# A change to a kernel

A Trainium2 kernel in raw Bass. Each change is traced through the code before it is run; then its result is given, and at the end why.

## The inputs

From the reference program:

~~~python
D_MODEL = 1024
BATCH = 1
SEQ = 512
DEPTH = 2
MLA_HEADS = 8
MLA_Q_LORA = 256
MLA_KV_LORA = 128
MLA_NOPE = 64
MLA_ROPE = 32
MLA_V = 64
SWA_HEADS = 8
SWA_KV_HEADS = 2
SWA_HEAD_DIM = 64
SWA_WINDOW = 128
SB_HEADS = 8
SB_HEAD_DIM = 64
D_FF = 4 * D_MODEL
BLOCK = 128
ROPE_THETA = 10000.0
EPS = 1e-6
N_BRANCHES = 3
MIX_A = MLA_HEADS * MLA_V
MIX_B = SWA_HEADS * SWA_HEAD_DIM
MIX_C = SB_HEADS * SB_HEAD_DIM
SPLIT_SIZES = (
    MLA_Q_LORA, MLA_KV_LORA, MLA_ROPE,
    SWA_HEADS * SWA_HEAD_DIM, SWA_KV_HEADS * SWA_HEAD_DIM, SWA_KV_HEADS * SWA_HEAD_DIM,
    SB_HEADS * SB_HEAD_DIM, SB_HEADS * SB_HEAD_DIM, SB_HEADS * SB_HEAD_DIM,
    N_BRANCHES * D_MODEL,
)
IN_WIDTH = sum(SPLIT_SIZES)
SPLIT_POINTS = [int(v) for v in np.cumsum(SPLIT_SIZES)[:-1]]
kernel_name = "hybrid_mla_swa_sinks_stickbreak_gated"
_drawn_inputs = setup_inputs
def setup_inputs(seed: int = 0) -> dict:
    key = jax.random.key(seed)
    ks = jax.random.split(key, 24)
    f32 = jnp.float32
    def dense(k, fan_in, fan_out):
        return jax.random.normal(k, (DEPTH, fan_in, fan_out), f32) * fan_in ** -0.5
    def gain(k, n):
        return 1.0 + 0.05 * jax.random.normal(k, (DEPTH, n), f32)
    x = jax.random.normal(ks[0], (BATCH, SEQ, D_MODEL), f32)
    start = jax.random.randint(ks[1], (BATCH, 1), 0, 1024, dtype=jnp.int32)
    positions = start + jnp.arange(SEQ, dtype=jnp.int32)[None, :]
    return {
        "x": x,
        "positions": positions,
        "g_mix_pre": gain(ks[2], D_MODEL),
        "w_in": dense(ks[3], D_MODEL, IN_WIDTH),
        "b_gate": 0.02 * jax.random.normal(ks[4], (DEPTH, N_BRANCHES * D_MODEL), f32),
        "g_q_lat": gain(ks[5], MLA_Q_LORA),
        "g_kv_lat": gain(ks[6], MLA_KV_LORA),
        "w_uq": dense(ks[7], MLA_Q_LORA, MLA_HEADS * (MLA_NOPE + MLA_ROPE)),
        "w_ukv": dense(ks[8], MLA_KV_LORA, MLA_HEADS * (MLA_NOPE + MLA_V)),
        "swa_sinks": 0.5 * jax.random.normal(ks[9], (DEPTH, SWA_HEADS), f32),
        "w_o_mla": dense(ks[10], MIX_A, D_MODEL),
        "w_o_swa": dense(ks[11], MIX_B, D_MODEL),
        "w_o_sb": dense(ks[12], MIX_C, D_MODEL),
        "w_out": dense(ks[13], D_MODEL, D_MODEL),
        "g_mix_post": gain(ks[14], D_MODEL),
        "g_mlp_pre": gain(ks[15], D_MODEL),
        "w_up": dense(ks[16], D_MODEL, D_FF),
        "w_down": dense(ks[17], D_FF, D_MODEL),
        "g_mlp_post": gain(ks[18], D_MODEL),
    }
def setup_inputs(seed=0):
    import zlib
    import numpy as np
    out = dict(_drawn_inputs(seed))
    spreads = {}
    factors = {'b_gate': 7.508, 'g_q_lat': 5.988, 'g_kv_lat': 3.084, 'swa_sinks': 7.632}
    for name, (base, spread) in spreads.items():
        noise = np.random.default_rng([zlib.crc32(name.encode()), seed]).standard_normal(out[name].shape)
        drawn = base * np.exp(spread * noise) if base else spread * noise
        out[name] = __import__('jax').numpy.asarray(drawn.astype(out[name].dtype))
    for name, factor in factors.items():
        out[name] = (out[name] * factor).astype(out[name].dtype)
    return out
~~~

## The kernel

This version passes the check below. Parts that the changes do not touch are left out, as marked.

~~~python
from contextlib import ExitStack
import concourse.bass as bass
import numpy as np
from concourse import mybir
ALU = mybir.AluOpType
ACT = mybir.ActivationFunctionType
F32 = mybir.dt.float32
F32R = mybir.dt.float32r
I32 = mybir.dt.int32
P = 128
DEPTH, D, SEQ = 2, 1024, 512
HEADS, HEAD = 8, 64
ROPE_DIM, Q_LORA, KV_LORA = 32, 256, 128
D_FF = 4096
# ... lines 15 to 18 left out
KT = D // P
NB = SEQ // P
PAIRS = HEADS // 2
CH = KT * P
GROUPS = D_FF // D
RING = 4
HALF = 5
ALL, HALF_A, HALF_B = slice(0, SEQ), slice(0, SEQ // 2), slice(SEQ // 2, SEQ)
HALVES = (HALF_A, HALF_B)
def order():
# ... lines 29 to 47 left out
    for p in range(PAIRS):
        more = p + 1 < PAIRS
        seq += own("stick", p + 1, 0) if more else own("gate", 2, 0)
        seq += turned("stick", 0, 2) if p == 0 else []
        seq += own("stick", p + 1, 1) if more else own("gate", 2, 1)
        seq += (own("stick_vt", p + 1) if more else own("gate", 2, 2)) + own("gate", 1, 2 * p)
        seq += (turned("stick", p + 1, 2) if more else own("gate", 2, 3)) + own("gate", 1, 2 * p + 1)
# ... lines 55 to 57 left out
    def halved(*name):
        return [e for t in range(HALF) for e in own(*name, t)] \
            + [((*name, t, h), (*name, t)) for h in range(2) for t in range(HALF, KT)]
    seq += halved("out")
    seq += [e for t in range(KT) for e in own("up", 0, t)]
    for g in range(GROUPS):
        if g + 1 < GROUPS:
            seq += [e for t in range(KT) for e in own("up", g + 1, t)]
        seq += [e for t in range(KT) for e in own("down", g, t)] if g + 1 < GROUPS else halved("down", g)
    return seq
ORDER = order()
T = {tile: k for k, (tile, _) in enumerate(ORDER)}
TILES = len(T)
C = {}
for _, _chunk in ORDER:
    if _chunk and _chunk not in C:
# ... lines 74 to 79 stand in the diff
FIRST = [(0, 1), (1, 2), (2, 4), (4, 8)]
APART = [("mla_k", 0)] + [("mla_v", j) for j in range(NB - 1)]
G = {tile: k for k, tile in enumerate(tile for tile in T if tile not in SIDE + APART)}
V_PRE, V_GATE, V_Q, V_KV, V_POST, V_MPRE, V_MPOST, V_SINK = 0, 8, 32, 34, 35, 43, 51, 59
VECS = V_SINK + HEADS
# ... lines 85 to 101 left out
POST, MPRE, MPOST = range(3)
# ... lines 103 to 110 left out
        self.sem, self.per, self.now = sem, per, now
    def __call__(self, n):
        return self.sem, self.per * self.now[0] + n
def trunk(nc, A_x, A_pos, A_w, A_vec, A_const, A_trig, A_first, out):
    x_spill = nc.dram_tensor("x_spill", (P, KT, SEQ), F32).ap()
    now = [0]
    with ExitStack() as ctx:
        at = [nc.sbuf_base + (-nc.sbuf_base) % 32]
        def place(name, shape, dt, offset=None):
            size = int(np.prod(shape[1:])) * 4
            if offset is None:
                offset = at[0]
                at[0] += size + (-size) % 32
            return nc.alloc_sbuf_tensor_at(name, shape, dt, offset=offset)
        def sem(name):
            return ctx.enter_context(nc.semaphore(name))
        h_hi, h_lo = (place(n, [P, KT, SEQ], F32R) for n in ("h_hi", "h_lo"))
        ring = at[0]
        raw = place("raw", [P, RING, CH], F32)
        w_lo = place("w_lo", [P, RING, CH], F32R, ring)
        w_hi = place("w_hi", [P, RING, CH], F32R)
# ... lines 132 to 134 left out
        vec_all = place("vec_all", [P, DEPTH * VECS], F32)
# ... lines 136 to 138 left out
        b_less = place("b_less", [P, DEPTH * KT], F32)
        def vec(i, rows=slice(0, P), layer=None):
            col = (now[0] if layer is None else layer) * VECS + i
            return vec_all[rows, col:col + 1]
        def less_b(i):
            col = now[0] * KT + i
            return b_less[:, col:col + 1]
        r1 = at[0]
# ... lines 147 to 152 stand in the diff
        y = place("y", [P, KT, SEQ], F32, r1 + 32768)
        r2 = at[0]
        at[0] += 36864
        x_home = at[0]
        x = place("x", [P, KT, SEQ], F32)
# ... lines 158 to 220 left out
        ra = place("ra", [P, SEQ], F32, r1 + 16384 + 6144)
        rb = place("rb", [P, SEQ], F32, r1 + 16384 + 8192)
        rp_hi = place("rp_hi", [P, SEQ], F32R, r1 + 16384 + 10240)
        rp_lo = place("rp_lo", [P, SEQ], F32R, r1 + 16384 + 12288)
        tables = [place(f"tt{i}", [P, SEQ], F32, r1 + 16384 + (10240, 12288, 2048)[i]) for i in range(3)]
        cos_r, sin_r = cf[:, 1, :], cf[:, 2, :]
        COS, SIN, QPE = (tab[:, i, :] for i in range(3))
        mqf = place("mqf", [P, SEQ], F32, r1 + 16384 + 14336)
# ... lines 229 to 239 left out
        ones_set, warmed = sem("ones_set"), sem("array_warmed")
        const_set = sem("const_set")
        angle_set = sem("angle_set")
        stored = sem("stored")
# ... lines 244 to 249 stand in the diff
        whi = signal("w_hi_ready", CHUNKS)
        wlo = signal("w_lo_ready", CHUNKS)
        full = signal("tile_full", TILES)
        side_free = signal("side_free", 2)
# ... lines 254 to 267 left out
        hlo = signal("h_lo_ready", 32)
        scaled_y = signal("scaled_y", 32)
        res = signal("residual", 32)
# ... lines 271 to 343 left out
        def cols_of(t, h):
            return HALVES[h] if t >= HALF else ALL
        def square_of(j, t, h):
            return (t, ALL) if j == MPRE else (t + h * (KT - HALF), cols_of(t, h))
# ... lines 348 to 351 left out
        def slot(name):
            if name in SIDE:
                return 2, 2 * now[0] + SIDE.index(name)
# ... lines 355 to 363 left out
            return (bank[5], bank[7], pv_bank, tile_bank(("mla_v", NB - 1)))[j]
        def freed(name):
            b, n = slot(name)
            return (free + [side_free.sem])[b], n + 1
# ... lines 368 to 374 stand in the diff
        def vt_at(p):
            return vt[1][:, :] if p else cf[:, 0, :]
        def gated_at(b, t):
            return gate2[:, t, :] if b == 2 and t < 4 else gate[:, t % 2, :]
# ... lines 379 to 382 left out
        with nc.Block() as block:
            @block.sync
            def _(sp):
                sp.dma_start(vec_all[:, :], A_vec).then_inc(vec_loaded, 16)
                for t in range(KT):
                    sp.dma_start(x[:, t, :], A_x[:, t, :]).then_inc(x_loaded[t], 16)
                for gc in range(3, DEPTH * CHUNKS):
# ... lines 390 to 398 stand in the diff
                        if t == 0:
                            sp.wait_ge(*full(T["o", 1, KT - 1] + 1))
# ... lines 401 to 408 stand in the diff
                    sp.dma_start(out[:, t, HALF_A], x[:, t, HALF_A]).then_inc(stored, 16)
                for t in range(KT):
                    sp.wait_ge(*res(3 * KT + t + 1))
                    sp.dma_start(out[:, t, HALF_B], x[:, t, HALF_B]).then_inc(stored, 16)
                sp.wait_ge(stored, 2 * 16 * KT)
            @block.tensor
            def _(pe):
                def three(o, pairs, start=True, last=True, mm=None):
                    n = len(pairs)
                    for i, ((a, al), (b, bl)) in enumerate(pairs):
                        for j, (s, m) in enumerate(((a, b), (a, bl), (al, b))):
# ... lines 420 to 424 left out
                def column_sums(to, parts):
                    for i, part in enumerate(parts):
# ... lines 427 to 432 left out
                def norm_sum(j, h=0):
                    e, cols = square_of(j, KT - 1, h)
                    pe.wait_ge(*summed(SUMMED_AT[j] + gathered(e - 1)))
                    pe.matmul(sum_bank(h)[:, cols], cst[:, ONE, :].bitcast(F32), acc[:, cols], start=True, stop=False)
                    pe.wait_ge(*squared(SQUARED_AT[j] + e + 1))
                    pe.matmul(sum_bank(h)[:, cols], cst[:, ONE, :].bitcast(F32), sq[:, e % 2, cols], start=False, stop=True)\
                      .then_inc(sum_all.sem, 1)
                def keep_warm(n):
                    for _ in range(n):
                        pe.matmul(bank[2][:, :], cst[:, ONE, :], cst[:, 0:4, :], start=True, stop=True,
                                  skip_group_check=True)
                def take_bank(name):
# ... lines 445 to 454 stand in the diff
                    take_bank(name)
                    for t in range(KT):
                        if ready:
                            pe.wait_ge(*ready[0](ready[1] + t + 1))
# ... lines 459 to 462 left out
                    mm.then_inc(full.sem, 1)
                def halved(name, hi, lo, j, ready=None):
                    for t, h, one in tiles_of(*name):
                        tile(one, hi, lo, ready if t == 0 else None,
                             (lambda: norm_sum(j)) if (t, h) == (HALF, 1) else None, cols_of(t, h))
                def three_halves(names, ready, j):
                    def piece(name, t, h):
                        cols = HALVES[h]
# ... lines 471 to 500 stand in the diff
                        if t in (0, 1, 2, 4):
                            pe.wait_ge(first_lo, (0, 1, 2, 4).index(t) + 1)
                        for name in names:
                            mm = three(tile_bank(name)[:, :], [(weight(C[name], t), (h_hi[:, t, :], h_lo[:, t, :]))],
                                       start=t == 0, last=t == KT - 1)
                            if t == KT - 1:
                                mm.then_inc(full.sem, 1)
                def turn(name, of_name, src):
                    pe.wait_ge(*freed(of_name))
                    take_bank(name)
                    for j in range(NB):
                        tok = slice(j * P, (j + 1) * P)
                        mm = pe.matmul(tile_bank(name)[:, tok], src[:, tok], cst[:, IDENT, :].bitcast(F32), start=j == 0,
                                       stop=True, skip_group_check=True)
                    mm.then_inc(full.sem, 1)
                def out_tile(b, t):
                    c, name = C["o", b, t // 2], ("o", b, t)
                    pe.wait_ge(*wlo(c + 1))
                    take_bank(name)
                    three(tile_bank(name)[:, :], [(weight(c, 4 * (t % 2) + q), (o_hi[b % 2][:, q, :], o_lo[b % 2][:, q, :]))
                                                  for q in range(PAIRS)]).then_inc(full.sem, 1)
# ... lines 522 to 557 left out
                def mla_q(h):
                    c = C["mla", h]
                    pe.wait_ge(*wlo(c + 1))
                    pe.wait_ge(*lat_l(2))
                    take_bank(("mla_q", h))
                    three(tile_bank(("mla_q", h))[:, :], [(weight(c, t), (cqn_hi[:, t, :], cqn_lo[:, t, :]))
                                                          for t in range(2)]).then_inc(full.sem, 1)
                    if h % 2 == 0:
# ... lines 566 to 569 left out
                        three(k_bank(h)[:, :], [(weight(c, 2), (ckn_hi[:, :], ckn_lo[:, :]))])\
                            .then_inc(full.sem, 1)
                def mla_v(j):
                    c, name = C["mla_v",], ("mla_v", j)
                    s, tok = chunk_at(c), slice(j * P, (j + 1) * P)
                    pe.wait_ge(*wlo(c + 1))
                    if j == NB - 1:
                        take_bank(name)
                    three(v_bank(j)[:, :], [((ckn_hi[:, tok], ckn_lo[:, tok]),
                                             (w_hi[:, s, 0:SEQ], w_lo[:, s, 0:SEQ]))]).then_inc(full.sem, 1)
# ... lines 580 to 603 left out
                def band_scores(t):
                    pe.wait_ge(*rpo_l(t + 2))
                    pe.wait_ge(*p_exp(banks_of(HEADS + 2 * t)))
                    for n, (j, q0, w, b, col) in enumerate(BANDED):
                        for i in range(3):
                            for r in range(2):
                                rows = slice(HEAD * r, HEAD * (r + 1))
# ... lines 611 to 623 left out
                def stick_scores(p):
# ... lines 625 to 629 left out
                    def piece(n, rows_of):
                        j, q0, w, b, col = CAUSAL[n]
                        key, query = slice(j * P, (j + 1) * P), slice(q0, q0 + w)
                        for i in range(3):
                            for r in rows_of:
                                rows = slice(HEAD * r, HEAD * (r + 1))
                                to, off = stick[r][b]
                                a = (stick_in_lo if i == 2 else stick_in_hi)(p, 1)[rows, key]
                                m = (stick_in_lo if i == 1 else stick_in_hi)(p, 0)[rows, query]
                                mm = pe.matmul(to[:, off + col:off + col + w], a, m, start=off + col == 0 and i == 0,
                                               stop=i == 2, skip_group_check=True)
                        return mm
                    piece(0, (0, 1)).then_inc(score_full.sem, 2)
                    piece(1, (0, 1))
                    piece(2, (0, 1)).then_inc(score_full.sem, 2)
                    piece(3, (0,)).then_inc(shared_half.sem, 1)
                    pe.wait_ge(*shared_half(p + 1))
                    piece(3, (1,)).then_inc(score_full.sem, 1)
# ... lines 648 to 674 left out
                def up(g):
# ... lines 676 to 680 left out
                        tile(("up", g, t), h_hi, h_lo)
                def down(g):
# ... lines 683 to 686 left out
                        tile(("down", g, t), u_hi[g % 2], u_lo[g % 2], (u_l, KT * g) if t == 0 else None)
# ... lines 688 to 691 left out
                for now[0] in range(DEPTH):
# ... lines 693 to 695 left out
                        three_tiles([("latent", i) for i in range(3)])
                    tile(("latent", 3), h_hi, h_lo, None, x_square_sum)
# ... lines 698 to 753 left out
                    for p in range(PAIRS):
                        more = p + 1 < PAIRS
# ... lines 756 to 784 left out
                        if more:
# ... lines 786 to 795 left out
                    up(0)
                    for g in range(GROUPS):
                        if g + 1 < GROUPS:
                            up(g + 1)
                        down(g)
                    if now[0] + 1 == DEPTH:
                        norm_sum(MPOST, 1)
            @block.scalar
            def _(act):
                LN_EXP = "natural_log_exp_and_others"
                def split(c):
# ... lines 807 to 815 stand in the diff
                       .then_inc(setup_act, 1)
                def square(j, t, src, h=0):
                    e, cols = square_of(j, t, h)
                    if e == 0 and (j or now[0]):
                        act.wait_ge(*summed(SUMMED_AT[j]))
                        act.wait_ge(*sum_all(SUMS_PRIOR[j]))
                    elif e == KT + 1:
                        act.wait_ge(*sum_all(SUM_OF[j, 0] + 1))
                    elif e > 1:
# ... lines 825 to 837 left out
                def tile_ready(name):
                    act.wait_ge(*full(T[name] + 1))
                def next_in(t, gain, cols=ALL):
                    act.activation(h_hi[:, t, cols], x[:, t, cols], ACT.Copy, scale=gain)\
                       .then_inc(hhi.sem, 2 if cols is ALL else 1)
                def x_square(t):
                    act.activation(xsq[:, t, :], x[:, t, :], ACT.Square).then_inc(x_sq.sem, 1)
                def soft_out(n):
                    to, rows = dn[0:HEAD, :], slice(HEAD, P)
                    if n < HEADS:
                        if n % 2:
                            to, rows = dn[HEAD:P, :], slice(0, HEAD)
# ... lines 850 to 861 left out
                def sink_exp(n):
# ... lines 863 to 865 left out
                    act.activation(dn[HEAD:P, :], bmxr[n % 2][HEAD:P, :].bitcast(F32), ACT.Exp, scale=-1.0,
                                   bias=vec(V_SINK + head, slice(HEAD, P))).then_inc(sink_e.sem, 1)
                def out_hi(n):
                    b, q = n // 2 // PAIRS, n // 2 % PAIRS
                    act.wait_ge(*pv_free(n + 1))
                    act.activation(o_hi[b][:, q, :], of[:, :], ACT.Copy).then_inc(o_h.sem, 1)
# ... lines 872 to 882 left out
                def soft_hi(n, src, dst):
# ... lines 884 to 886 left out
                    act.activation(dst, src, ACT.Copy).then_inc(p_h.sem, 1)
                def mla_q(h):
                    act.wait_ge(*mq_f(h + 1))
                    act.activation(mq_hi[:, h % 2, :], mqf[:, :], ACT.Copy).then_inc(mq_h.sem, 1)
                    if h % 2 == 0:
                        tile_ready(("mla_k", h))
                        for s in range(2):
                            act.activation(mk_hi[0:HEAD, s, :], k_bank(h)[HEAD * s:HEAD * (s + 1), :],
                                           ACT.Copy).then_inc(mk_h.sem, 1)
# ... lines 896 to 901 left out
                def rope(n, name, scale):
# ... lines 903 to 905 left out
                    act.activation(rp_hi[:, :], tile_bank(name)[:, :], ACT.Copy, scale=scale).then_inc(rp_h.sem, 1)
                def rope_out(n, dst):
                    act.wait_ge(*rp_sum(n + 1))
                    act.activation(dst, ra[:, :], ACT.Copy).then_inc(rpo_h.sem, 1)
                def stick_in(p, i):
# ... lines 911 to 922 left out
                    act.activation(stick_in_hi(p, i), src, ACT.Copy).then_inc(sbh.sem, 1)
# ... lines 924 to 931 left out
                def stick_hi(h):
# ... lines 933 to 935 left out
                    act.activation(sp_hi[:, :], fb[h % 2][:, :], ACT.Copy).then_inc(sp_h.sem, 1)
# ... lines 937 to 943 left out
                def stick_probs_hi(h):
                    act.wait_ge(*a_exp(3 * h + 3))
                    act.wait_ge(*pv_full(2 * HEADS + h))
                    act.activation(p_hi[:, :], fb[h % 2][:, :], ACT.Copy).then_inc(p_h.sem, 1)
                def stick_part(h):
# ... lines 949 to 951 left out
                    act.activation(ra[HEAD * (h % 2):HEAD * (h % 2 + 1), :], pv_bank[0:HEAD, :], ACT.Copy)                       .then_inc(sbo_part.sem, 1)
                def stick_out(p):
                    act.wait_ge(*sbo(2 * p + 2))
                    act.activation(o_hi[0][:, p, :], ra[:, :], ACT.Copy).then_inc(sbo_h.sem, 1)
# ... lines 956 to 966 left out
                def mix_high(t):
                    act.wait_ge(*mix_add(KT + t + 1))
                    act.activation(mix_hi[:, t, :], mix[:, t, :], ACT.Copy).then_inc(mix_h.sem, 1)
                def up(g):
# ... lines 971 to 986 left out
                def down(g):
                    for t in range(KT):
                        split(C["down", g, t] + 2)
                def out_part(t, h):
                    name = ("out", t, h) if t >= HALF else ("out", t)
                    cols = cols_of(t, h)
                    tile_ready(name)
                    act.activation(y[:, t, cols], tile_bank(name)[:, cols], ACT.Copy).then_inc(free_of(name), 1)
                    act.wait_ge(*freed(name))
                    square(POST, t, y, h)
                def down_part(t, h):
                    act.wait_ge(*freed(("down", GROUPS - 1, t, h) if t >= HALF else ("down", GROUPS - 1, t)))
                    square(MPOST, t, y, h)
                def first_high(i):
                    act.wait_ge(first_loaded[i], 16)
                    act.activation(first(w_hi, i), first(raw, i), ACT.Copy).then_inc(first_hi, 1)
# ... lines 1003 to 1021 left out
                act.sem_inc(whi.sem, 3)
# ... lines 1023 to 1029 left out
                act.activation(tri01[:, :], cst_f[:, TRI01 * P:(TRI01 + 1) * P], ACT.Copy).then_inc(const_set, 1)
# ... lines 1031 to 1033 left out
                for now[0] in range(DEPTH):
                    for i in range(3):
                        tile_ready(("latent", i))
                        act.activation(cf[:, i, :], tile_bank(("latent", i))[:, :], ACT.Copy)\
                           .then_inc(free_of(("latent", i)), 1)
                    for i in range(3):
                        act.wait_ge(*freed(("latent", i)))
# ... lines 1041 to 1051 left out
                    for i, to in enumerate((cqn_hi[:, 0, :], cqn_hi[:, 1, :], ckn_hi[:, :])):
                        act.wait_ge(*hf_set(i + 1))
                        act.activation(to, hf[:, i, :], ACT.Copy).then_inc(lat_h.sem, 1)
                    act.wait_ge(*kr_sum(1))
                    for s in range(2):
                        act.activation(mk_hi[HEAD:P, s, :], ra[HEAD:P, :], ACT.Copy).then_inc(kr_hi.sem, 1)
                    mla_q(0)
                    act.wait_ge(*kr_lo(1))
                    act.activation(mk_lo[HEAD:P, 1, :], mk_lo[HEAD:P, 0, :], ACT.Copy).then_inc(kr_lo.sem, 1)
# ... lines 1061 to 1070 left out
                    act.wait_ge(bias_less, DEPTH)
# ... lines 1072 to 1100 left out
                    act.activation(wv_hi[:, :, :, 0:HEAD],
                                   tile_bank(("swa_v",))[:, :].rearrange("p (j v d) -> p j v d", j=NB, v=2),
                                   ACT.Copy).then_inc(wv_h.sem, 1)
# ... lines 1104 to 1132 left out
                    for p in range(PAIRS):
                        h, more = 2 * p, p + 1 < PAIRS
# ... lines 1135 to 1173 left out
                        if not more:
# ... lines 1175 to 1187 left out
                        if t % 2:
                            split(C["o", 2, t // 2] + 2)
                            mix_high(t - 3)
                            mix_high(t - 2)
                    mix_high(KT - 2)
# ... lines 1193 to 1212 stand in the diff
                        next_in(t, vec(V_MPRE + t), HALF_B)
                        if t == 3:
                            split(C["up", 0, 3])
                    up(0)
                    for g in range(GROUPS - 1):
# ... lines 1218 to 1225 stand in the diff
                    if now[0] + 1 == DEPTH:
                        down_part(HALF + 1, 1)
                        down_part(HALF + 2, 1)
                        norm_guess(MPOST, 1)
                    else:
                        for t in range(KT):
                            act.wait_ge(*res(2 * KT + t + 1))
# ... lines 1233 to 1242 stand in the diff
                            next_in(t, vec(V_PRE + t, layer=now[0] + 1), HALF_B)
                            x_square(t)
                            act.dma_start(x_spill[:, t, :], x[:, t, :]).then_inc(spilled, 16)
                            if t == 3:
                                split(CHUNKS + 3)
            @block.vector
            def _(dve):
# ... lines 1250 to 1276 left out
                    dve.sem_inc(angle_set, 1)
                def split(c):
                    gc = now[0] * CHUNKS + c
                    if gc >= DEPTH * CHUNKS:
# ... lines 1281 to 1288 stand in the diff
                        return
                    dve.wait_ge(*squared(SQUARED_AT[j] + e + 1))
                    if t == 1:
                        if j or now[0]:
# ... lines 1293 to 1311 left out
                def next_lo(t, n, gain, cols=ALL):
                    dve.wait_ge(*hhi(n))
                    dve.scalar_tensor_tensor(out=h_lo[:, t, cols], in0=x[:, t, cols], scalar=gain,
                                             in1=h_hi[:, t, cols].bitcast(F32), op0=ALU.mult,
                                             op1=ALU.subtract).then_inc(hlo.sem, 2 if cols is ALL else 1)
                def residual(t, h, n0, gain, then):
                    cols, n1 = HALVES[h], n0 + KT * h
                    if t < KT:
                        n = n1 + t
                        if t > 2:
                            dve.wait_ge(*res(n - 2))
                        dve.scalar_tensor_tensor(out=hf[:, t % 3, cols], in0=y[:, t, cols], scalar=vec(gain + t),
                                                 in1=rstd[:, cols], op0=ALU.mult, op1=ALU.mult).then_inc(scaled_y.sem, 1)
                    if 1 <= t <= KT:
# ... lines 1326 to 1329 left out
                        dve.tensor_tensor(x[:, t - 1, cols], x[:, t - 1, cols], hf[:, (t - 1) % 3, cols], ALU.add)\
                           .then_inc(res.sem, 1)
                    if t > 1 and then:
                        then(t - 2, h)
                def tile_ready(name):
                    dve.wait_ge(*full(T[name] + 1))
# ... lines 1336 to 1343 left out
                def probs_lo(n, src, hi, lo):
                    dve.wait_ge(*p_h(n + 1))
                    dve.tensor_tensor(lo, src, hi.bitcast(F32), ALU.subtract).then_inc(p_l.sem, 1)
# ... lines 1347 to 1367 left out
                def soft_out(n):
                    dve.wait_ge(*den_inv(2 * n + 2))
                    rows = slice(HEAD * (n % 2), HEAD * (n % 2 + 1))
# ... lines 1371 to 1389 left out
                def mla_qk(h):
# ... lines 1391 to 1393 left out
                    if h % 2 == 0:
                        keys = k_bank(h)
                        dve.wait_ge(*mk_h(h + 1))
                        dve.tensor_tensor(mk_lo[0:HEAD, 0, :], keys[0:HEAD, :], mk_hi[0:HEAD, 0, :].bitcast(F32),
                                          ALU.subtract).then_inc(mk_l.sem, 1)
                        dve.wait_ge(*mk_h(h + 2))
                        dve.tensor_tensor(mk_lo[0:HEAD, 1, :], keys[HEAD:P, :], mk_hi[0:HEAD, 1, :].bitcast(F32),
                                          ALU.subtract).then_inc(k_freed(h)[0], 1)
# ... lines 1402 to 1428 left out
                def rope_turn(n, name, dst, hi):
# ... lines 1430 to 1437 left out
                    dve.tensor_tensor(dst, ra[:, :], hi.bitcast(F32), ALU.subtract).then_inc(rpo_l.sem, 1)
# ... lines 1439 to 1461 left out
                def stick_v_low(p):
                    name, v = ("stick", p, 2), sb_v[p % 2]
                    dve.wait_ge(*sbh(3 * p + 3))
                    dve.tensor_tensor(v[:, :, :, HEAD:P], tile_bank(name)[:, :].rearrange("p (j r d) -> p j r d", j=NB, r=2),
                                      v[:, :, :, 0:HEAD].bitcast(F32), ALU.subtract).then_inc(free_of(name), 1)
# ... lines 1467 to 1486 left out
                def stick_sum(h):
                    rows = slice(HEAD * (h % 2), HEAD * (h % 2 + 1))
                    dve.wait_ge(*sbo_part(h + 1))
                    dve.tensor_tensor(ra[rows, :], pv_bank[HEAD:P, :], ra[rows, :], ALU.add).then_inc(sbo.sem, 1)
# ... lines 1491 to 1513 left out
                def up(g):
                    for t in range(KT):
# ... lines 1516 to 1534 left out
                        dve.tensor_tensor(u_lo[g % 2][:, t, :], usq[:, n % 2, :], u_hi[g % 2][:, t, :].bitcast(F32),
                                          ALU.subtract).then_inc(u_l.sem, 1)
                        if g == 0:
                            gather(MPRE, t)
                def down(g):
                    for t in range(KT):
# ... lines 1541 to 1545 left out
                        else:
                            dve.wait_ge(*freed(("down", g - 1, t)))
# ... lines 1548 to 1587 left out
                dve.sem_inc(wlo.sem, 3)
# ... lines 1589 to 1596 left out
                for now[0] in range(DEPTH):
# ... lines 1598 to 1622 left out
                    def latent_lo(i, lo, hi):
                        dve.wait_ge(*lat_h(i + 1))
                        dve.tensor_tensor(lo, hf[:, i, :], hi.bitcast(F32), ALU.subtract).then_inc(lat_l.sem, 1)
                    tile_ready(("latent", 3))
                    kr_bank = tile_bank(("latent", 3))
                    dve.tensor_tensor(tmp[:, :], tab[:, 3, :], rstd_x[:, :], ALU.mult).then_inc(kr_part.sem, 1)
                    dve.wait_ge(*kr_part(1))
                    dve.tensor_tensor(rb[:, :], kr_bank[:, :], tmp[:, :], ALU.mult).then_inc(free_of(("latent", 3)), 1)
# ... lines 1631 to 1644 left out
                    dve.wait_ge(*freed(("latent", 3)))
# ... lines 1646 to 1648 left out
                    dve.tensor_tensor(mk_lo[HEAD:P, 0, :], ra[HEAD:P, :], mk_hi[HEAD:P, 0, :].bitcast(F32),
                                      ALU.subtract).then_inc(kr_lo.sem, 1)
# ... lines 1651 to 1707 left out
                    dve.tensor_tensor(wv_lo[:, :, :, 0:HEAD],
                                      tile_bank(("swa_v",))[:, :].rearrange("p (j v d) -> p j v d", j=NB, v=2),
                                      wv_hi[:, :, :, 0:HEAD].bitcast(F32), ALU.subtract).then_inc(free_of(("swa_v",)), 1)
# ... lines 1711 to 1744 left out
                    for p in range(PAIRS):
                        h, more = 2 * p, p + 1 < PAIRS
# ... lines 1747 to 1816 left out
                        gated(2, t + 1)
                        if t:
                            mix_low(t - 2)
                            mix_low(t - 1)
# ... lines 1821 to 1828 stand in the diff
                        next_lo(t, (2 + h) * KT + t + 1, vec(V_MPRE + t), HALVES[h])
                    for t in range(KT + 2):
# ... lines 1831 to 1842 stand in the diff
                        if t == 5:
                            split(C["up", 0, 3])
                    up(0)
                    for g in range(GROUPS - 1):
                        up(g + 1)
# ... lines 1848 to 1855 stand in the diff
                        next_lo(t, (4 + h) * KT + t + 1, vec(V_PRE + t, layer=now[0] + 1), HALVES[h])
                    for t in range(KT + 2):
                        residual(t, 0, 2 * KT, V_MPOST, layer_lo if more else None)
                        if t == 0:
# ... lines 1860 to 1872 stand in the diff
                        if t == 5 and more:
                            split(CHUNKS + 3)
            @block.gpsimd
            def _(pool):
# ... lines 1877 to 1891 left out
                for now[0] in range(DEPTH):
# ... lines 1893 to 1922 left out
def constants():
# ... lines 1924 to 1931 left out
    full, part = inv(HEAD)[row % (HEAD // 2)], inv(ROPE_DIM)[row % (ROPE_DIM // 2)]
# ... lines 1933 to 2010 left out
~~~

## The check

Each version is built for the chip and then run in the instruction-level simulator with its race detector on. The run must end, and the outputs must be finite and agree with the reference within bounds. A version can fail by a data race, a semaphore race, a deadlock, NaN or inf, wrong values, a read of memory that it has not written, or a refusal by the build. The simulator fills memory that was never written with NaN and refuses most reads of bytes that still belong to an earlier tile. The race detector takes semaphore waits and drains, with what follows from them, as order. Queue order serves between TensorE's matmuls and transposes, except in the row-tile case below; on another engine it does not order a compute instruction's write after an earlier compute instruction's read, whatever the distance. It also counts as data races, when nothing orders them, two engines on one PSUM bank and 32-partition quadrant, reads included; two matmuls from different row tiles of one tiling mode into one bank and quadrant; and two Pool instructions in which different Q7 cores both read or both write the same 16 partitions, the cores being counted from each operand's start partition. A wait on an engine's compute instruction covers its earlier compute instructions. Most reads of SBUF or PSUM bytes last written under another tensor's name are refused, padding included.

## Change 1, to the kernel above

~~~diff
--- before.py
+++ after.py
@@ -74,6 +74,10 @@
         C[_chunk] = len(C)
 CHUNKS = len(C)
 LAST = [max(T[tile] for tile, chunk in ORDER if chunk and C[chunk] == c) for c in range(CHUNKS)]
+SIDE_CHUNKS = [l * CHUNKS + C[name] for l in range(DEPTH) for name in (("latent", 1), ("latent", 2), ("up", 0, 1), ("up", 0, 2))
+               if l or name[0] == "up"]
+IN_RING = [gc for gc in range(DEPTH * CHUNKS) if gc not in SIDE_CHUNKS]
+RING_AT = {gc: n for n, gc in enumerate(IN_RING)}
 WIDTH = [4 * P if name == ("mla_v",) else (3 - name[1] % 2) * P if name[0] == "mla" else CH for name in C]
 OUT_CHUNKS = [C["out", t] for t in range(KT)]
 SIDE = [("latent", 2), ("up", 0, 2)]
@@ -147,6 +151,9 @@
         at[0] += 49152
         o_hi = [place("o_hi0", [P, PAIRS, SEQ], F32R, r1)]
         o_lo = [place("o_lo0", [P, PAIRS, SEQ], F32R, r1 + 8192)]
+        side_raw = place("side_raw", [P, 2, CH], F32, r1 + 8192)
+        side_lo = place("side_lo", [P, 2, CH], F32R, r1 + 8192)
+        side_hi = place("side_hi", [P, 2, CH], F32R, r1 + 24576)
         mix = place("mix", [P, KT, SEQ], F32, r1 + 32768)
         u_hi = [place("u_hi0", [P, KT, SEQ], F32R, r1)]
         u_lo = [place("u_lo0", [P, KT, SEQ], F32R, r1 + 16384)]
@@ -244,6 +251,7 @@
         spilled = sem("x_spilled")
         setup_act, setup_dve = sem("setup_act"), sem("setup_dve")
         loaded = [sem(f"loaded{s}") for s in range(RING)]
+        side_loaded = [sem(f"side_loaded{s}") for s in range(2)]
         free = [sem(f"tile_free{b}") for b in range(2)]
         def signal(name, per):
             return Signal(sem(name), per, now)
@@ -368,7 +376,17 @@
         def free_of(name):
             return freed(name)[0]
         def chunk_at(c):
-            return (now[0] * CHUNKS + c) % RING
+            return RING_AT[now[0] * CHUNKS + c] % RING
+        def chunk_in(gc, ring_buffer, side_buffer):
+            if gc in RING_AT:
+                return ring_buffer[:, RING_AT[gc] % RING, :]
+            return side_buffer[:, SIDE_CHUNKS.index(gc) % 2, :]
+        def landed(gc):
+            if gc in RING_AT:
+                n = RING_AT[gc]
+                return loaded[n % RING], 16 * (n // RING + (n % RING == 3))
+            n = SIDE_CHUNKS.index(gc)
+            return side_loaded[n % 2], 16 * (n // 2 + 1)
         def first(buffer, i):
             a, b = FIRST[i]
             return buffer[:, 0:3, :].rearrange("p s k -> p (s k)")[:, 3 * P * a:3 * P * b]
@@ -390,9 +408,13 @@
                     c = gc % CHUNKS
                     if gc == RING:
                         sp.dma_start(cst_f[:, :], A_const).then_inc(const_loaded, 16)
-                    if gc >= RING:
-                        now[0] = (gc - RING) // CHUNKS
-                        sp.wait_ge(*full(LAST[(gc - RING) % CHUNKS] + 1))
+                    if gc in SIDE_CHUNKS:
+                        now[0] = gc // CHUNKS - (c < C["up", 0, 1])
+                        sp.wait_ge(*full(T[("o", 2, KT - 1) if c >= C["up", 0, 1] else ("down", GROUPS - 2, KT - 1)] + 1))
+                    elif gc >= RING:
+                        gone = IN_RING[RING_AT[gc] - RING]
+                        now[0] = gone // CHUNKS
+                        sp.wait_ge(*full(LAST[gone % CHUNKS] + 1))
                     now[0] = gc // CHUNKS
                     if c in OUT_CHUNKS:
                         t = OUT_CHUNKS.index(c)
@@ -401,8 +423,8 @@
                             if now[0]:
                                 sp.wait_ge(spilled, 16 * KT * now[0])
                         sp.dma_start(x[:, t, :], (x_spill if now[0] else A_x)[:, t, :]).then_inc(x_loaded[t], 16)
-                    sp.dma_start(raw[:, gc % RING, 0:WIDTH[c]], A_w[gc // CHUNKS, c][:, 0:WIDTH[c]])\
-                      .then_inc(loaded[gc % RING], 16)
+                    sp.dma_start(chunk_in(gc, raw, side_raw)[:, 0:WIDTH[c]], A_w[gc // CHUNKS, c][:, 0:WIDTH[c]])\
+                      .then_inc(landed(gc)[0], 16)
                 now[0] = DEPTH - 1
                 for t in range(KT):
                     sp.wait_ge(*res(2 * KT + t + 1))
@@ -445,10 +467,11 @@
                     if slot(name)[1]:
                         pe.wait_ge(free_of(name), slot(name)[1])
                 def weight(c, i):
-                    s = chunk_at(c)
                     if not now[0] and c < 3:
                         s, i = divmod(3 * i + c, KT)
-                    return (w_hi[:, s, i * P:(i + 1) * P], w_lo[:, s, i * P:(i + 1) * P])
+                        return (w_hi[:, s, i * P:(i + 1) * P], w_lo[:, s, i * P:(i + 1) * P])
+                    gc, rows = now[0] * CHUNKS + c, slice(i * P, (i + 1) * P)
+                    return (chunk_in(gc, w_hi, side_hi)[:, rows], chunk_in(gc, w_lo, side_lo)[:, rows])
                 def tile(name, hi, lo, ready=None, halfway=None, cols=ALL):
                     c = chunk_of(name)
                     pe.wait_ge(*wlo(c + 1))
@@ -471,30 +494,21 @@
                         return three(tile_bank(name)[:, cols],
                                      [(weight(C[name], t), (h_hi[:, t, cols], h_lo[:, t, cols]))],
                                      start=t == 0 and h == 0, last=t == KT - 1)
-                    ahead = 3
-                    for name in names[0:2]:
+                    for name in names:
                         pe.wait_ge(*wlo(C[name] + 1))
                         take_bank(name)
-                    for t in range(ahead):
-                        pe.wait_ge(*hlo(ready + t + 1))
-                        for name in names[0:2]:
-                            piece(name, t, 0)
-                        if t == 1:
-                            layer = now[0]
-                            now[0] = layer - (j == MPOST)
-                            norm_sum(j, 1)
-                            now[0] = layer
-                    pe.wait_ge(*wlo(C[names[2]] + 1))
-                    take_bank(names[2])
-                    for t in range(ahead):
-                        piece(names[2], t, 0)
                     for h in range(2):
-                        for t in range(0 if h else ahead, KT):
+                        for t in range(KT):
                             pe.wait_ge(*hlo(ready + KT * h + t + 1))
                             for name in names:
                                 mm = piece(name, t, h)
                                 if h and t == KT - 1:
                                     mm.then_inc(full.sem, 1)
+                            if (t, h) == (0, 0):
+                                layer = now[0]
+                                now[0] = layer - (j == MPOST)
+                                norm_sum(j, 1)
+                                now[0] = layer
                 def three_tiles(names):
                     for t in range(KT):
                         pe.wait_ge(*hlo(2 * t + 2))
@@ -807,9 +821,10 @@
                     gc = now[0] * CHUNKS + c
                     if gc >= DEPTH * CHUNKS:
                         return
-                    act.wait_ge(loaded[gc % RING], 16 * (gc // RING + (gc % RING == 3)))
+                    act.wait_ge(*landed(gc))
                     w = WIDTH[c % CHUNKS]
-                    act.activation(w_hi[:, gc % RING, 0:w], raw[:, gc % RING, 0:w], ACT.Copy).then_inc(whi.sem, 1)
+                    act.activation(chunk_in(gc, w_hi, side_hi)[:, 0:w], chunk_in(gc, raw, side_raw)[:, 0:w], ACT.Copy)\
+                       .then_inc(whi.sem, 1)
                 def table_sin(n, to, i, rows):
                     act.wait_ge(angle_set, n)
                     act.activation(to[rows, :], tab[rows, i, :], ACT.Sin, scale=trig[rows, 4 * i + 3:4 * i + 4])\
@@ -1193,20 +1208,26 @@
                     mix_high(KT - 1)
                     act.preload_act_table_set(LN_EXP)
                     for t in range(KT):
-                        if t < KT - 1:
-                            split(C["out", t] + 2)
+                        split(C["out", t] + 2)
+                        if t == KT - 2:
+                            split(C["up", 0, 1])
+                        elif t == KT - 1:
+                            split(C["up", 0, 2])
                         out_part(t, 0)
                     norm_guess(POST)
                     out_part(HALF, 1)
                     for t in range(KT):
+                        if t < 2:
+                            act.wait_ge(*res(t + 1))
+                            next_in(t, vec(V_MPRE + t), HALF_A)
+                            if t == 0:
+                                out_part(HALF + 1, 1)
+                            continue
                         act.wait_ge(*res(t + 1))
                         next_in(t, vec(V_MPRE + t), HALF_A)
-                        if t == 0:
-                            out_part(HALF + 1, 1)
-                            split(C["up", 0, 1])
-                        elif t == 2:
+                        if t == 2:
                             out_part(HALF + 2, 1)
-                            split(C["up", 0, 2])
+                        elif t == 4:
                             norm_guess(POST, 1)
                     for t in range(KT):
                         act.wait_ge(*res(KT + t + 1))
@@ -1218,8 +1239,11 @@
                         up(g + 1)
                         down(g)
                     for t in range(KT):
-                        if t < KT - 1:
-                            split(C["down", GROUPS - 1, t] + 2)
+                        split(C["down", GROUPS - 1, t] + 2)
+                        if t == KT - 2:
+                            split(CHUNKS + 1)
+                        elif t == KT - 1:
+                            split(CHUNKS + 2)
                         down_part(t, 0)
                     norm_guess(MPOST)
                     down_part(HALF, 1)
@@ -1233,10 +1257,9 @@
                             next_in(t, vec(V_PRE + t, layer=now[0] + 1), HALF_A)
                             if t == 0:
                                 down_part(HALF + 1, 1)
-                                split(CHUNKS + 1)
                             elif t == 2:
                                 down_part(HALF + 2, 1)
-                                split(CHUNKS + 2)
+                            elif t == 4:
                                 norm_guess(MPOST, 1)
                         for t in range(KT):
                             act.wait_ge(*res(3 * KT + t + 1))
@@ -1281,8 +1304,8 @@
                         return
                     dve.wait_ge(*whi(c + 1))
                     w = WIDTH[c % CHUNKS]
-                    dve.tensor_tensor(w_lo[:, gc % RING, 0:w], raw[:, gc % RING, 0:w],
-                                      w_hi[:, gc % RING, 0:w].bitcast(F32), ALU.subtract).then_inc(wlo.sem, 1)
+                    dve.tensor_tensor(chunk_in(gc, w_lo, side_lo)[:, 0:w], chunk_in(gc, raw, side_raw)[:, 0:w],
+                                      chunk_in(gc, w_hi, side_hi)[:, 0:w].bitcast(F32), ALU.subtract).then_inc(wlo.sem, 1)
                 def gather(j, t, h=0):
                     e, cols = square_of(j, t, h)
                     if t in (0, KT - 1):
@@ -1821,8 +1844,11 @@
                     mix_low(KT - 2)
                     mix_low(KT - 1)
                     for t in range(KT):
-                        if t < KT - 1:
-                            split(C["out", t] + 2)
+                        split(C["out", t] + 2)
+                        if t == KT - 2:
+                            split(C["up", 0, 1])
+                        elif t == KT - 1:
+                            split(C["up", 0, 2])
                         gather(POST, t)
                     norm_refine(POST)
                     def mlp_lo(t, h):
@@ -1831,12 +1857,9 @@
                         residual(t, 0, 0, V_POST, mlp_lo)
                         if t == 0:
                             gather(POST, HALF, 1)
-                        elif t == 2:
+                        elif t == 3:
                             gather(POST, HALF + 1, 1)
-                            split(C["up", 0, 1])
-                        elif t == 4:
-                            split(C["up", 0, 2])
-                        elif t == 5:
+                        elif t == 6:
                             norm_refine(POST, 1)
                     for t in range(KT + 2):
                         residual(t, 1, 0, V_POST, mlp_lo)
@@ -1848,8 +1871,11 @@
                         down(g)
                     more = now[0] + 1 < DEPTH
                     for t in range(KT):
-                        if t < KT - 1:
-                            split(C["down", GROUPS - 1, t] + 2)
+                        split(C["down", GROUPS - 1, t] + 2)
+                        if t == KT - 2:
+                            split(CHUNKS + 1)
+                        elif t == KT - 1:
+                            split(CHUNKS + 2)
                         down_part(t, 0)
                     norm_refine(MPOST)
                     def layer_lo(t, h):
@@ -1860,13 +1886,9 @@
                             down_part(HALF, 1)
                         elif t == 2:
                             down_part(HALF + 1, 1)
-                            if more:
-                                split(CHUNKS + 1)
                         elif t == 3:
                             down_part(HALF + 2, 1)
-                        elif t == 4 and more:
-                            split(CHUNKS + 2)
-                        elif t == 5:
+                        elif t == 6:
                             norm_refine(MPOST, 1)
                     for t in range(KT + 2):
                         residual(t, 1, 2 * KT, V_MPOST, layer_lo if more else None)
~~~

### Trace

1. Hunks in order.
- Constants: `SIDE_CHUNKS` (layer 0: up 1, 2; layer 1: latent 1, 2, up 1, 2), `IN_RING`, `RING_AT`.
- SBUF: `side_raw` and `side_lo` both at r1+8192, `side_hi` at r1+24576, shape [P, 2, CH].
- Semaphores: `side_loaded[0..1]`.
- Helpers: `chunk_at`, `chunk_in`, `landed` map a chunk to its ring slot or side slot.
- Sync loop: new waits for side chunks, ring reuse by `RING_AT`, new destination and semaphore.
- TensorE: `weight` goes through `chunk_in`; `three_halves` takes all three names from t=0, with `norm_sum(j, 1)` after (0, 0).
- ScalarE: `split` uses `landed`/`chunk_in`; the splits in the `out` and last `down` loops change; `norm_guess(.., 1)` moves to t == 4.
- VectorE: the same splits; half-B gathers move to t == 3 in the `out` part; `norm_refine(.., 1)` moves to t == 6.

2. Sizes. CH = 8·128 = 1024, so a side buffer is 2·1024·4 = 8192 bytes per partition. `side_raw`/`side_lo` cover r1+8192 to r1+16384, exactly `o_lo0`; `side_hi` covers r1+24576 to r1+32768 and stops at `mix`. All fit the existing region, so no new space is taken.

3. Does the ring count agree with its loads? Chunks 0 to 2 come through the first path. Gc 3 has n = 3 and waits 16·(0+1) on `loaded[3]`; gc 4 has n = 4 and waits 16·1 on `loaded[0]`; gc 7 waits 16·(1+1) on `loaded[3]`. Each slot's count equals its DMAs. Side: layer 0 up 1 has n = 0, `side_loaded[0]` at 16; layer 1 latent 1 has n = 2, the same semaphore at 32. Layer 1 up 1 has n = 4, at 48. The counts close.

4. Can the early side load overwrite live data? Up 1 waits for `full(T["o", 2, KT-1] + 1)`. The o tiles with b = 2 use `o_lo[0]`, whose last TensorE read is in that tile, so its completion covers the `side_raw` bytes. Layer 1 latent chunks wait for the last tile of down 2, which is the last reader of `u_hi[0]` and `u_lo[0]`; down 3 reads index 1. Both waits hold for those named readers. `u_hi0` rows 4 to 7 overlap `side_lo`, but their values come from up tiles 4 onward, behind the three tiles that read the side weights. Other tenants of r1 have placements left out.

5. Ring reuse by SP: up 3 now has out 5 four places behind it in `IN_RING`, since up 1 and up 2 are skipped. It waits on `LAST` of out 5, the tile `("out", 5, 1)`, issued by TensorE before the up tiles. No cycle appears in this wait alone.

6. Which chunk does each split name? `halved("out")` gives first chunk appearances out 0 through out 7, then up 0,0 onward. Hence C[out,6]+2 is C[up,0,0] and C[out,7]+2 is C[up,0,1]. The old loop stopped at t = 6 by `if t < KT - 1`, and up 1 was split later by name.
- The new loop at t = 0 splits out 2 and at t = 5 splits out 7.
- At t = 6 it splits up 0, then `split(C["up", 0, 1])`.
- At t = 7, `split(C["out", t] + 2)` is up 1 again, then up 2.
So up 1 is split twice on ScalarE and twice on VectorE.

7. The same question for down. `halved("down", 3)` ends ORDER, so C[down,3,7] = CHUNKS−1. At t = 6 the index is CHUNKS, followed by CHUNKS+1; at t = 7, `C["down", GROUPS-1, 7] + 2` is CHUNKS+1 again. This is a second duplicate, latent 1 of layer 1. In layer 1 both return early on `gc >= DEPTH * CHUNKS`.

8. Does `split` guard against a repeat? The printed ScalarE body is `act.wait_ge(*landed(gc))` then the activation with `whi.sem` +1. For up 1 in layer 0 the wait is `side_loaded[0]` at 16, already met. VectorE waits `whi(c + 1)`, already met by the first split, and subtracts again. Neither body skips a repeated chunk.

9. Is the repeat harmless, writing the same values again? `side_lo` and `side_raw` share an offset. The first VectorE split writes low parts over the raw weights. ScalarE's second split then reads `side_raw[:, 0, :]`, and nothing in it waits on VectorE's first `wlo` increment. Between the splits ScalarE runs `out_part(6, 0)`: it waits for the tile, for its own free increment, and inside `square` for lines left out. Could those order it? In VectorE's program gather 6 comes after both t = 6 splits, but gather 6 itself needs square 6. A wait made by square 6 can therefore cover only gathers up to 5, which precede the split of up 1. The ScalarE read is thus unordered with VectorE's write of the same bytes.

10. There is also the reverse pair. VectorE's first split of up 1 reads `side_hi` slot 0; ScalarE's second activation rewrites that slot with no wait on VectorE. VectorE's second split waits only for `whi(c + 1)`, so it is unordered with that rewrite as well. VectorE's own second read of `side_raw` follows its first write of `side_lo` without a wait on `wlo`; the Trainium skill's VectorE page says the pipeline drain does not make such a same-engine read safe. Gather 6's wait on ScalarE's square does not cover that write either, by step 9.

11. If the second read came after the write, it would see bytes last written as `side_lo`, which the check also refuses, and the high part would become a rounding of the low part. Further on, `whi` and `wlo` run one ahead: three increments, for up 1 twice and up 0, put the count at the value meant for up 2. TensorE's `wlo(C[up,0,2] + 1)` can then pass before up 2 is converted. Ring chunks after that inherit the lead.

12. Remaining places. `norm_sum(j, 1)` after the first piece waits for the half-B gathers. VectorE reaches `gather(POST, HALF + 1, 1)` at t = 3 and ScalarE supplies `out_part(HALF + 1, 1)` at t = 0, ahead of it, and `HALF + 2` at t = 2. `norm_guess(POST, 1)` at t = 4 precedes `norm_refine` at t = 6. The residual it needs, `res(5)`, is issued at VectorE t = 5, before that refine. No cycle shows there; the inner waits of both norm steps are left out.

13. Ranking. The duplicate split of up 1 in layer 0 is met first, and its read of `side_raw` against the write of `side_lo`, plus the rewrite of `side_hi` under VectorE's read, is unordered on every schedule. A refused read of bytes belonging to `side_lo` is the close rival, since the same instruction meets it when VectorE has already written; wrong weights come later. The expected first report is a data race.

Verdict before the run: it fails with a data race (chance of passing: 3 in 100).

### Result

The version read memory that it had not written, or went out of bounds.

~~~text
RuntimeError: Attempt to read data for sbuf tensor side_raw_64 (id: 21) accessed memory that's potentially conflicting with
  - side_lo_65 (line 128, 
~~~

## Trying a fix

Steps 6 to 9 found this: the second split of up 1 reads `side_raw` (id 21) after `side_lo` was written over it. The message is cut after line 128. Restoring `if t < KT - 1` removes that split and step 7's duplicate, keeping the early conversions.

~~~diff
--- before.py
+++ after.py
@@ -1209,5 +1209,6 @@
                     act.preload_act_table_set(LN_EXP)
                     for t in range(KT):
-                        split(C["out", t] + 2)
+                        if t < KT - 1:
+                            split(C["out", t] + 2)
                         if t == KT - 2:
                             split(C["up", 0, 1])
@@ -1240,5 +1241,6 @@
                         down(g)
                     for t in range(KT):
-                        split(C["down", GROUPS - 1, t] + 2)
+                        if t < KT - 1:
+                            split(C["down", GROUPS - 1, t] + 2)
                         if t == KT - 2:
                             split(CHUNKS + 1)
@@ -1845,5 +1847,6 @@
                     mix_low(KT - 1)
                     for t in range(KT):
-                        split(C["out", t] + 2)
+                        if t < KT - 1:
+                            split(C["out", t] + 2)
                         if t == KT - 2:
                             split(C["up", 0, 1])
@@ -1872,5 +1875,6 @@
                     more = now[0] + 1 < DEPTH
                     for t in range(KT):
-                        split(C["down", GROUPS - 1, t] + 2)
+                        if t < KT - 1:
+                            split(C["down", GROUPS - 1, t] + 2)
                         if t == KT - 2:
                             split(CHUNKS + 1)
~~~

Each of these chunks is now split once on ScalarE and once on VectorE, in chunk order, so `whi` and `wlo` match their waits again and `side_raw` is read only before `side_lo` replaces it. No space or semaphore is added. The remaining risk is a fault hidden by the first: a tenant of r1 in the left-out placements that is live beside `side_hi`, or an inner wait of the moved norm steps. A pass is more likely than not. Chance of passing: 70 in 100.

The patched version passed the check.

The cut message names the two tensors but neither the chunk nor the engine; that the read is in the repeated split of up 1 follows from the code. The run confirms the restored `if t < KT - 1`: with each side chunk split once per engine, the refused read is gone and no other fault shows in the simulator; the patched version was not run on a chip. It cures the fault by removing the repeats, gives up no overlap or part of the change, and adds no wait. The four hunks were tested together, so the guards at the last-down loops are not proven alone.

## Why change 1 failed

Raw and low parts that share an offset allow one split per load. Before the change the guard stopped the loop at up 0, and up 1 was split only by name. The change removed the guard and kept the split by name, inside the same loop.

A chip would be harmed (not run). By the code, up 1's high part comes from its low part if ScalarE's repeat follows VectorE's first write. Otherwise VectorE's repeat subtracts from the low part. Later waits can pass a chunk early.

The trace in hindsight. Steps 6 to 11 reached the cause; step 13 named the wrong report. It put the race first because it is "unordered on every schedule", and called the refused read "the close rival". Being unordered does not decide which check speaks first.

The stated rule, "Most reads of SBUF or PSUM bytes last written under another tensor's name are refused", here stops the run at the read itself, once the write has landed. The printed order made that likely. Between its two splits ScalarE has `tile_ready(name)` for out 6, a copy, a wait on `freed` and a square. VectorE needs only one subtraction after `whi(c + 1)`. Step 13 did not weigh this work, although step 11 had already stated the refusal.

The race pairs of steps 9 and 10 are inferred from the printed waits and the program order, since parts of `square` and `gather` are left out, and no run shows them reported. Two details are wrong without changing the outcome. Step 1 says that the half-B gathers move to t == 3, but only `gather(POST, HALF + 1, 1)` does; `gather(POST, HALF, 1)` stays at t == 0. Step 4 speaks of three tiles that read the side weights, but only up 1 and up 2 read them, and up 0 reads the ring. Step 7's repeat of CHUNKS+1 is absent from the patched version, but no run met it alone. The counts in steps 3, 5, 6 and 7 hold on recount.

To carry over. When an explicit split is added beside a loop that splits `index + 2`, list every chunk number both produce, since a chunk whose low part overwrites its raw part must be split only once per load on each engine. If a repeat is found, compare the work between the aliased write and the repeated read before choosing between a race and a refused read.
